# A change to a kernel

A Trainium2 kernel in raw Bass for eight cores. Each change is traced through the code before it is run; then its result is given, and at the end why.

## The inputs

From the reference program:

~~~python
D_MODEL = 1024
BATCH = 8
SEQ = 4096
DEPTH = 4
DEC_BATCH = 8
DEC_SEQ = 64
PAST_LEN = 2048
CHUNK = 64
D_MIX = D_MODEL
D_CONV = D_MIX // 2
D_POOL = D_MIX - D_CONV
CONV_WIDTH = 31
POOL_WINDOWS = (2, 4, 8, 16)
N_POOL_GROUPS = len(POOL_WINDOWS)
POOL_GROUP = D_POOL // N_POOL_GROUPS
MAX_POOL = max(POOL_WINDOWS)
D_FF = 4 * D_MODEL
PLE_DIM = 256
EPS = 1e-6
kernel_name = "hybrid_conv_pool_stream_step"
def setup_inputs(seed: int = 0) -> dict:
    key = jax.random.key(seed)
    ks = jax.random.split(key, 24)
    f32 = jnp.float32
    nrm = lambda k, s, sc: (jax.random.normal(k, s, f32) * sc).astype(f32)
    return {
        "x_prompt": nrm(ks[0], (BATCH, SEQ, D_MODEL), 1.0),
        "x_sample": nrm(ks[1], (DEC_BATCH, DEC_SEQ, D_MODEL), 1.0),
        "p_prompt": nrm(ks[2], (DEPTH, BATCH, SEQ, PLE_DIM), 1.0),
        "p_sample": nrm(ks[3], (DEPTH, DEC_BATCH, DEC_SEQ, PLE_DIM), 1.0),
        "cache_conv": nrm(ks[4], (DEPTH, DEC_BATCH, CONV_WIDTH - 1, D_CONV), 1.0),
        "cache_pool": nrm(ks[5], (DEPTH, DEC_BATCH, MAX_POOL - 1, D_POOL), 1.0),
        "w_in": nrm(ks[6], (DEPTH, D_MODEL, 2 * D_CONV + D_POOL), D_MODEL ** -0.5),
        "conv_w": nrm(ks[7], (DEPTH, CONV_WIDTH, D_CONV), CONV_WIDTH ** -0.5),
        "conv_b": nrm(ks[8], (DEPTH, D_CONV), 0.02),
        "ln_g": 1.0 + nrm(ks[9], (DEPTH, D_CONV), 0.05),
        "ln_b": nrm(ks[10], (DEPTH, D_CONV), 0.02),
        "pool_w": nrm(ks[11], (DEPTH, N_POOL_GROUPS, POOL_GROUP, POOL_GROUP), POOL_GROUP ** -0.5),
        "pool_scale": 1.0 + nrm(ks[12], (DEPTH, D_POOL), 0.05),
        "w_out": nrm(ks[13], (DEPTH, D_MIX, D_MODEL), D_MIX ** -0.5),
        "g_mix": 1.0 + nrm(ks[14], (DEPTH, D_MODEL), 0.05),
        "g_ffn": 1.0 + nrm(ks[15], (DEPTH, D_MODEL), 0.05),
        "g_ple": 1.0 + nrm(ks[16], (DEPTH, D_MODEL), 0.05),
        "w_ff1": nrm(ks[17], (DEPTH, D_MODEL, D_FF), D_MODEL ** -0.5),
        "w_ff2": nrm(ks[18], (DEPTH, D_FF, D_MODEL), D_FF ** -0.5),
        "w_ple": nrm(ks[19], (DEPTH, PLE_DIM, D_MODEL), PLE_DIM ** -0.5),
        "w_gate": nrm(ks[20], (DEPTH, D_MODEL, D_MODEL), D_MODEL ** -0.5),
        "g_final": 1.0 + nrm(ks[21], (D_MODEL,), 0.05),
    }
~~~

## The kernel

This version passes the check below. Parts that the changes do not touch are left out, as marked.

~~~python
import collections
import contextlib
import itertools
import numpy as np
import concourse.bass as bass
import concourse.mybir as mybir
from concourse.bass_utils import run_bass_kernel_spmd
F32 = mybir.dt.float32
BF16 = mybir.dt.bfloat16
ALU = mybir.AluOpType
AF = mybir.ActivationFunctionType
AX = mybir.AxisListType
NCORES = 8
D = 1024
KD = D // 128
SEQ = 4096
DEC = 64
DEPTH = 4
# ... lines 19 to 22 left out
T = 512
NTILE = SEQ // T
UW = 2048
POOL_W = (2, 4, 8, 16)
P = 8
N = T // P
NS = DEC // P
NG = 32
CH = 16
NK = 5
NX = NK * P
SW = 8 * NX * CH
NV = 3 * KD + 4 * 3
C_GMIX, C_GFFN, C_GPLE, C_LG, C_LB, C_PS = 0, 8, 16, 24, 28, 32
C_GFIN = DEPTH * NV
NCOL = C_GFIN + KD
U_W, U_O, U_F1, U_F2, U_G, U_P, NU = 0, 6, 10, 26, 42, 46, 47
CV = ((0, 6), (6, 4), (10, 4), (14, 4), (18, 4), (22, 4), (26, 4), (30, 4), (34, 4), (38, 4), (42, 5))
NI = NTILE * DEPTH
ITEMS = [(t, l) for l in range(DEPTH) for t in range(NTILE)]
INDEX = {it: i for i, it in enumerate(ITEMS)}
FIRST = [min(i for i in range(NI) if ITEMS[i][1] == l) for l in range(DEPTH)]
LEAVES = [i + 2 >= NI or ITEMS[i + 2][0] != ITEMS[i][0] for i in range(NI)]
# ... lines 46 to 51 left out
CV_SLOT = {}
for l_ in range(1, DEPTH):
    for n_ in range(NCV):
        CV_SLOT[32 * (FIRST[l_ - 1] + 1) + n_ * 32 * (FIRST[l_] - FIRST[l_ - 1] - 2) // NCV] = (l_, n_)
class Plan:
    def __init__(self, kind):
        self.kind = kind
        self.sg, self.g, self.sy, self.xq, self.sm = 0, (3, 4), -1, (), 6
        self.w, self.c, self.ln, self.q, self.si, self.o, self.sf = (8, 9, 10), (11, 12, 14, 15), 16, 20, 21, (22, 23), 25
        if kind in ("first", "fresh", "result"):
            self.xq, self.sm = (5, 6, 7, 8), 9
            self.w, self.c, self.ln, self.q, self.si, self.o, self.sf = (11, 12, 13), (14, 15, 17, 18), 19, 23, 24, (25, 26), 28
        if kind == "result":
            self.sy, self.xq, self.sm = 6, (7, 8, 8, 9), 10
            self.w, self.c, self.ln, self.q, self.si, self.o, self.sf = (12, 13, 14), (15, 16, 18, 19), 20, 24, 25, (26, 27), 29
class Steps:
# ... lines 68 to 72 left out
    def at(self, l, name):
        if name in self.last:
            return len(self.names) * DEPTH + self.last.index(name) + 1
        return len(self.names) * l + self.names.index(name) + 1
# ... lines 77 to 84 left out
def plan_of(j):
    if j < 1:
        return Plan("first")
    if layer_of(j - 1) == DEPTH - 1:
        return Plan("result")
    return Plan("fresh" if LEAVES[j - 1] else "normal")
def x_loads(i):
    return sum(1 for k in range(i % 2, i + 1, 2) if k < 2 or LEAVES[k - 2])
def results(i):
    return sum(1 for k in range(i + 1) if ITEMS[k][1] == DEPTH - 1)
def sample_mix(j):
    return FIRST.index(j + 1) if j + 1 in FIRST else None
def sample_gate(j):
    return FIRST.index(j - 1) if j - 1 in FIRST else None
def sample_ff(j):
    return FIRST.index(j) if j in FIRST else None
def build_program():
    nc = bass.Bass("TRN2", target_bir_lowering=False)
    def din(name, shape):
        return nc.dram_tensor(name, list(shape), F32, kind="ExternalInput").ap()
    def dout(name, shape):
        return nc.dram_tensor(name, list(shape), F32, kind="ExternalOutput").ap()
    def dscratch(name, shape):
        return nc.dram_tensor(name, list(shape), BF16, kind="Internal").ap()
    xp = din("xp", [NTILE, KD, 128, T]); xs = din("xs", [128, KD * DEC])
    pp = din("pp", [DEPTH, NTILE, 2, 128, T]); psm = din("psm", [DEPTH, 2, 128, DEC])
    cc = din("cc", [DEPTH, 128, NG * 4]); cpl = din("cpl", [DEPTH, 128, 4 * P * 2])
    tabd = din("tabd", [128, NCOL]); cbd = din("cbd", [128, DEPTH * NG])
    wall = din("wall", [DEPTH, NU, 128, UW]); cw = din("cw", [DEPTH, 4, 128, 8 * NX])
    pwall = din("pwall", [DEPTH, 128, 512])
    yp = dout("yp", [NTILE, KD, 128, T]); ys = dout("ys", [128, KD * DEC])
# ... lines 116 to 119 left out
    xb = nc.dram_tensor("xb", [NTILE, KD, 128, T], F32, kind="Internal").ap()
    with contextlib.ExitStack() as st:
# ... lines 122 to 125 left out
        x = [sb("x%d" % s, [128, KD, T], F32) for s in range(2)]
        h = [sb("h%d" % s, [128, KD, T], BF16) for s in range(2)]
# ... lines 128 to 133 left out
        taps = sb("taps", [128, 8 * NX], F32); mask = sb("mask", [128, CH], F32)
        pt = sb("pt", [128, 2, T], BF16)
        c2 = sb("c2", [128, NG, 4 + N], BF16)
        cv = sb("cv", [128, 4, T], F32)
        cvg = cv.reshape([128, 8, 4, N])
        X = sb("X", [128, 4, T], F32)
        cb = X.bitcast(BF16).reshape([128, 8 * T])[:, 0:NG * (4 + N)].rearrange("p (q n) -> p q n", n=4 + N)
        cbm = cb.rearrange("p (b m) n -> p b m n", m=4)
        Xa = X.reshape([128, P, 4, N])
# ... lines 143 to 150 left out
        tab = sb("tab", [128, NCOL], F32); cbt = sb("cbt", [128, DEPTH * NG], F32)
# ... lines 152 to 157 left out
        xS = sb("xS", [128, KD, DEC], F32); hS = sb("hS", [128, KD, DEC], BF16)
        hidS = sb("hidS", [128, 32, DEC], BF16); sqS = sb("sqS", [128, KD, DEC], BF16)
        rS = sb("rS", [128, DEC], F32); tS = sb("tS", [128, KD, DEC], F32)
        hfS = hidS.bitcast(F32).reshape([128, 1024])
# ... lines 162 to 164 left out
        c2S = hidS.reshape([128, 2048])[:, 1664:2048].rearrange("p (g n) -> p g n", n=4 + NS)
        lqS = sqS.bitcast(F32).reshape([128, NG, NS])
        cS = tS.bitcast(BF16).reshape([128, 1024])[:, 512:896].rearrange("p (q n) -> p q n", n=4 + NS)
# ... lines 168 to 175 left out
        setup = sem("setup"); ready = sem("ready"); dset = sem("dset"); gset = sem("gset")
        cvd = [[sem("cvd%d_%d" % (a, g)) for g in range(len(CV))] for a in range(2)]
        tpl = sem("tpl"); dSm = sem("dSm"); cvp = [sem("cvp%d" % a) for a in range(2)]
# ... lines 179 to 184 left out
        xl = [[sem("xl%d%d" % (s, i)) for i in range(2)] for s in range(2)]
# ... lines 186 to 200 left out
        tp = Steps(sPE, "st_m ln q st_f st_g ple", ("st_y",))
# ... lines 202 to 205 left out
        def tcol(l, base, k):
            c = C_GFIN + k if l is None else l * NV + base + k
            return tab[:, c:c + 1]
        def tcols(l, base, n, w):
            c = C_GFIN if l is None else l * NV + base
            return tab[:, c:c + n].rearrange("p (k o) -> p k o", o=1).to_broadcast([128, n, w])
        def over(t2, n, w):
            return t2.rearrange("p (o n) -> p o n", o=1).to_broadcast([128, n, w])
# ... lines 214 to 219 left out
        def mx_base(j):
            return {-1: 0, 0: 10, NI: 20 + 14 * (NI - 2) + 4}.get(j, 20 + 14 * (j - 1))
# ... lines 222 to 228 left out
        for j in range(-1, NI + 1):
            if j >= 1:
                MX += [(j - 1, U_G + q, pG, 16 * (j - 1) + 4 * (q + 1)) for q in range(4)]
            if j + 1 < NI:
# ... lines 233 to 243 left out
        FF_AT = load_counts([n // 32 for n in range(32 * NI)], NF)
        MX_AT = load_counts([u[0] for u in MX], NM)
        SM_AT = [sum(1 for k in range(n % 2, n + 1, 2) if k // 4 not in FIRST) for n in range(4 * NI)]
        ONE_AT = load_counts(range(NI), 1)
        def stored(e, sems, n):
            e.wait_ge(sems[n % len(sems)], 16 * (n // len(sems) + 1))
        def copied(e, i, u):
            l = layer_of(i)
            if l and i == FIRST[l]:
# ... lines 253 to 264 left out
        def load_mx(e, n):
            i, u = MX[n][0:2]
            if n >= NM and MX[n - NM][0] == 0:
                stored(e, wmx, MX0.index(n - NM))
            if i == 1:
                stored(e, wmx, [MX[k][1] for k in MX0].index(u))
# ... lines 271 to 273 left out
        def load_sm(e, n):
            i, m = divmod(n, 4)
            l = layer_of(i)
            if (n - 2) // 4 in FIRST:
                matrix_stored(e, l, (n - 2) % 4)
            if i - 1 in FIRST:
# ... lines 280 to 283 left out
        def load_wpl(e, i):
# ... lines 285 to 287 left out
            if l and i == FIRST[l]:
# ... lines 289 to 295 left out
        def used_units(j, f):
            p = plan_of(j)
            used = []
            if j >= 1 and f in p.g:
                used += [mx_gate(j, 2 * p.g.index(f) + q) for q in range(2)]
            if j + 1 < NI and f in p.w:
                used += [mx_w(j, 2 * p.w.index(f) + q) for q in range(2)]
# ... lines 303 to 308 stand in the diff
                u = (U_F1 if f < 16 else U_F2 - 16) + f
                e.wait_ge(ffl[0][f % NF], 16 * FF_AT[f][1])
                e.dma_start(out=wb[0, u], in_=ffr[f % NF][:, :]).then_inc(wff[f % NF], 16)
            for n in used_units(j, f):
                if MX[n][0] == 0:
                    e.wait_ge(mxl[0][n % NM], 16 * MX_AT[n][1])
                    e.dma_start(out=wb[0, MX[n][1]], in_=mxr[n % NM][:, :]).then_inc(wmx[MX0.index(n) % NM], 16)
            if j + 1 in FIRST:
                l = layer_of(j + 1)
                for m in range(4):
# ... lines 319 to 328 stand in the diff
            if j == 1 and f == p.g[0]:
                e.wait_ge(pll[0], 16)
                e.dma_start(out=wb[0, U_P], in_=plw[:, :]).then_inc(wpe, 16)
        def loads(e, j, f, mine):
            p = plan_of(j)
            if 0 <= j < NI:
                n = 32 * j + f
                if n + NF < 32 * NI and mine((n + NF) // 32):
                    e.wait_ge(pF, 40 * j + 2 * f + 2 if f < 16 else 40 * j + 33 + (f - 16) // 2)
                    load_ff(e, n + NF)
            for n in used_units(j, f):
# ... lines 340 to 347 stand in the diff
            if j in FIRST and f == 2 and mine(j + 1):
                for m in range(2):
                    e.wait_ge(pC, 4 * j + 3 + m)
                    load_sm(e, 4 * (j + 1) + m)
            if 1 <= j < NI and f == p.g[1] + 1 and mine(j):
# ... lines 353 to 356 left out
            if j + 2 < NI and f == p.q and mine(j + 2):
# ... lines 358 to 361 left out
        def col2(w, k, mm):
            return w[:, k * 256 + mm * 128:k * 256 + mm * 128 + 128]
        def mixbank(j, q):
            return bkM[(44 * (j + 1) + q) % 3]
        def mixbank_free(e, j, q):
            jp, qp = divmod(44 * (j + 1) + q - 3, 44)
            jp -= 1
            if jp < -1 or (qp < 16 and jp < 1) or (qp >= 16 and jp + 1 >= NI):
# ... lines 370 to 372 left out
            elif qp < 24:
                e.wait_ge(dC if qp % 2 else aGl, 4 * (jp + 1) + (qp - 16) // 2 + 1)
            elif qp < 28:
                e.wait_ge(aU, 4 * (jp + 1) + qp - 24 + 1)
            elif qp < 32:
                e.wait_ge(dCv, 4 * (jp + 1) + qp - 28 + 1)
            elif qp < 36:
# ... lines 380 to 390 left out
        def pe(e):
# ... lines 392 to 394 left out
            def stat_s(l, kind):
                e.wait_ge(sACT, ta.at(l, "sq_" + kind))
                for k in range(KD):
                    inst = e.matmul(bkS[:, 0:DEC], lhsT=ones_d[:, :], rhs=sqS[:, k, :], start=k == 0, stop=k == KD - 1)
                tp.mark(inst, l, "st_" + kind)
            def ff1(j, f):
# ... lines 401 to 405 left out
                for mm in range(2):
                    o = 2 * f + mm
                    bk = bkF[(40 * j + o) % 3]
                    ffbank_free(e, 40 * j + o)
                    for k in range(KD):
                        if o == 0:
                            e.wait_ge(dH["f"], 8 * j + k + 1)
                        inst = e.matmul(bk[:, 0:T], lhsT=col2(w, k, mm), rhs=h[s][:, k, :], start=k == 0, stop=k == KD - 1)
                    if ls is not None:
                        if o == 0:
                            e.wait_ge(sDVE, td.at(ls, "h_f"))
                        elif o % 8 == 0:
                            e.wait_ge(sACT, ta.at(ls, "r%d" % (o // 8 - 1)))
                        oo = (o % 8) * DEC
                        for k in range(KD):
                            inst = e.matmul(bkS[:, oo:oo + DEC], lhsT=col2(w, k, mm), rhs=hS[:, k, :], start=k == 0, stop=k == KD - 1)
# ... lines 422 to 445 left out
            def gate(j, m):
# ... lines 447 to 449 left out
                q, mm = m // 2, m % 2
                n = mx_gate(j, q)
                w = mxr[n % NM]
                if mm == 0:
# ... lines 454 to 456 left out
                for k in range(KD):
                    if m == 0:
                        e.wait_ge(dH["g"], 8 * i + k + 1)
                    inst = e.matmul(bk[:, 0:T], lhsT=col2(w, k, mm), rhs=h[s][:, k, :], start=k == 0, stop=k == KD - 1)
                inst.then_inc(pG, 1)
                if ls is not None:
                    if m == 0:
                        e.wait_ge(sDVE, td.at(ls, "h_g"))
                    for k in range(KD):
                        e.matmul(bkS[:, m * DEC:(m + 1) * DEC], lhsT=col2(w, k, mm), rhs=hS[:, k, :], start=k == 0, stop=k == KD - 1)
# ... lines 467 to 471 left out
                for k in range(2):
                    inst = e.matmul(bk[:, 0:T], lhsT=plw[:, k * D + m * 128:k * D + (m + 1) * 128], rhs=pt[:, k, :],
                                    start=k == 0, stop=k == 1)
                inst.then_inc(pG, 1)
            def ple_s(l):
                e.wait_ge(spl, 16 * (l + 1))
                e.wait_ge(sACT, ta.at(l, "tt"))
                for m in range(KD):
# ... lines 480 to 483 left out
            def w_in(j, idx):
# ... lines 485 to 489 left out
                mm = idx % 2
                if mm == 0:
# ... lines 492 to 494 left out
                for k in range(KD):
                    if idx == 0:
                        e.wait_ge(dH["m"], 8 * i + k + 1)
                    inst = e.matmul(bk[:, 0:T], lhsT=col2(w, k, mm), rhs=h[s][:, k, :], start=k == 0, stop=k == KD - 1)
                if ls is not None:
                    if idx == 0:
                        e.wait_ge(sDVE, td.at(ls, "h_m"))
                    elif idx == 8:
                        e.wait_ge(sDVE, td.at(ls, "tl"))
                    oo = (idx % 2) * 256 + (idx // 2) * DEC if idx < 8 else (idx - 8) * DEC
                    for k in range(KD):
                        inst = e.matmul(bkS[:, oo:oo + DEC], lhsT=col2(w, k, mm), rhs=hS[:, k, :], start=k == 0, stop=k == KD - 1)
                inst.then_inc(pW, 1)
            def conv(j, m):
# ... lines 509 to 512 left out
                if i in FIRST:
                    e.wait_ge(dSm, 2 * (4 * layer_of(i) + m + 1))
# ... lines 515 to 520 left out
                for g in range(8):
                    for k in range(NK):
                        c0 = g * NX * CH + P * (NK - 1 - k) * CH
                        inst = e.matmul(bk[:, g * N:(g + 1) * N], lhsT=w[:, c0:c0 + 128], rhs=c2[:, 4 * g + m, k:k + N],
                                        start=k == 0, stop=k == NK - 1)
                if ls is not None:
# ... lines 527 to 529 left out
                    for g in range(8):
                        for k in range(NK):
                            c0 = g * NX * CH + P * (NK - 1 - k) * CH
# ... lines 533 to 536 left out
            def ln_stat(j):
# ... lines 538 to 545 left out
                inst.then_inc(pL, 1)
                if ls is not None:
                    e.wait_ge(sDVE, td.at(ls, "sc"))
# ... lines 549 to 565 stand in the diff
                                        start=True, stop=True)
                    tp.mark(inst, ls, "q")
            def w_out(j, m):
# ... lines 569 to 573 left out
                mm = m % 2
                if mm == 0:
# ... lines 576 to 580 left out
                for kk, k in enumerate((4, 5, 6, 7, 0, 1, 2, 3)):
                    if m == 0 and k < 4:
                        e.wait_ge(aSi, 4 * i + k + 1)
                    inst = e.matmul(bk[:, 0:T], lhsT=col2(w, k, mm), rhs=h[s][:, k, :], start=kk == 0, stop=kk == 7)
                if ls is not None:
# ... lines 586 to 588 left out
                    for kk, k in enumerate((4, 5, 6, 7, 0, 1, 2, 3)):
                        inst = e.matmul(bkS[:, m * DEC:(m + 1) * DEC], lhsT=col2(w, k, mm), rhs=hS[:, k, :], start=kk == 0, stop=kk == 7)
                inst.then_inc(pO, 1)
            e.wait_ge(ready, 2)
            for j in range(-1, NI + 1):
                p = plan_of(j)
                mix = j + 1 < NI
                for f in range(32):
                    if 0 <= j < NI:
# ... lines 598 to 601 left out
                    if j >= 1:
                        if f == p.sg:
                            e.wait_ge(aR["f"], 2 * min(j + 1, NI))
# ... lines 605 to 607 left out
                        if f in p.g:
                            for m in range(4):
                                gate(j, 4 * p.g.index(f) + m)
# ... lines 611 to 616 left out
                    if mix:
                        if f == p.sm:
                            if p.kind == "result":
# ... lines 620 to 623 left out
                        if f in p.w:
                            for q in range(4):
                                w_in(j, 4 * p.w.index(f) + q)
                        if f in p.c:
# ... lines 628 to 635 stand in the diff
                        if f == p.sf:
                            stat("f", j + 1, sq0[3])
                            if sample_mix(j) is not None:
                                stat_s(sample_mix(j), "f")
        def act(e):
            def square(kind, n, k, src):
                acc, sq = (acc1, sq1) if kind == "g" else (acc0, sq0)
                nb = len(sq)
                if k > nb:
                    e.wait_ge(gA[kind], 7 * n + k - nb)
                e.activation(out=acc[:, :] if k == 0 else sq[k % nb][:, :], in_=src, func=AF.Square).then_inc(aQ[kind], 1)
# ... lines 647 to 653 left out
                ta.mark(e.activation(out=sqS[:, :, :], in_=xS[:, :, :], func=AF.Square), l, "sq_" + kind)
            def root_s(l, kind):
                e.wait_ge(sPE, tp.at(l, "st_" + kind))
# ... lines 657 to 665 stand in the diff
                        g = o // 8
                        ta.mark(e.activation(out=hidS[:, 8 * g:8 * g + 8, :], in_=phases(bkS[:, 0:512], DEC), func=AF.Relu), ls, "r%d" % g)
            def gate(j, m):
# ... lines 669 to 673 left out
            def gate_square(j, k):
                i = j - 1
                if layer_of(i) < DEPTH - 1 and LEAVES[i]:
                    return
                e.wait_ge(dXG, 8 * i + k + 1)
                if layer_of(i) == DEPTH - 1:
# ... lines 680 to 685 stand in the diff
                if m == 3:
                    e.wait_ge(dC, 4 * i + 1)
                e.activation(out=tg[m % 3][:, :], in_=mixbank(j, 16 + 2 * m)[:, 0:T], func=AF.Tanh, scale=0.5).then_inc(aGl, 1)
            def halos(j):
# ... lines 690 to 695 left out
                if ti == 0:
                    z = zero.rearrange("p (a b) -> p a b", b=1)
                    e.activation(out=cb[:, :, 0:4], in_=z.to_broadcast([128, NG, 4]), func=AF.Copy).then_inc(aHc, 1)
                    e.activation(out=ub[:, :, :, 0:2], in_=zero.rearrange("p (a b c) -> p a b c", b=1, c=1).to_broadcast([128, 4, P, 2]),
# ... lines 700 to 723 left out
            def ln_square(j, m):
                i = j + 1
                e.wait_ge(dCv, 4 * i + m + 1)
# ... lines 727 to 732 stand in the diff
                e.wait_ge(dV, 2 * i + 2)
                e.activation(out=rs[:, :], in_=m2[:, :], func=AF.Ln).then_inc(aLr, 1)
                e.wait_ge(aLr, 2 * i + 1)
                e.activation(out=rs[:, :], in_=rs[:, :], func=AF.Exp, scale=-0.5).then_inc(aLr, 1)
            def ln_root_s(l):
                e.wait_ge(sPE, tp.at(l, "ln"))
# ... lines 739 to 755 left out
            def mix_s(l):
                i = FIRST[l]
# ... lines 758 to 765 left out
            def u_evict_s(l):
                e.wait_ge(pW, 12 * FIRST[l] + 12)
                ta.mark(e.activation(out=ubS[:, :, :, 2:2 + NS], in_=bkS[:, 0:256].rearrange("p (m a n) -> p m a n", m=4, n=NS),
                                     func=AF.Copy), l, "u")
                e.wait_ge(sACT, ta.at(l, "u"))
                if l:
# ... lines 772 to 778 stand in the diff
                for f in range(32):
                    if j >= 1 and f == 0:
# ... lines 781 to 787 stand in the diff
                            square_s(sample_gate(j), "g")
                    if 0 <= j < NI and f >= 18 and f % 2 == 0:
                        k = (f - 18) // 2
                        e.wait_ge(dF, 8 * j + k + 1)
                        square("g", j, k, x[j % 2][:, k, :])
                    if j >= 1:
# ... lines 794 to 817 left out
                        if f == p.sy:
                            root("y", results(j - 1) - 1)
                            if sample_gate(j) is not None:
# ... lines 821 to 830 stand in the diff
                            ls = sample_mix(j)
                            if ls is not None:
# ... lines 833 to 840 left out
                        if f in p.w:
                            q = p.w.index(f)
# ... lines 843 to 857 left out
                        if f in p.c:
                            ln_square(j, p.c.index(f))
# ... lines 860 to 864 left out
                                ta.mark(e.activation(out=lqS[:, :, :], in_=cvS[:, :, :], func=AF.Square), ls, "lq")
                        if f == p.ln:
# ... lines 867 to 874 stand in the diff
                                silu(j, m)
                            if sample_mix(j) is not None:
                                ls = sample_mix(j)
                                e.wait_ge(sxm, 128 * (ls + 1))
                                for m in range(4):
                                    ta.mark(e.activation(out=phases(hS[:, m, :], NS), in_=XS[:, :, m, :], func=AF.Silu, bias=tcol(ls, C_LB, m),
                                                         scale=tcol(ls, C_LG, m)), ls, "si%d" % m)
                        if f in p.o:
                            for m in range(4):
                                k = 4 * p.o.index(f) + m
                                e.wait_ge(dXO, 8 * i + k + 1)
                                square("f", i, k, x[i % 2][:, k, :])
# ... lines 887 to 893 left out
        def dve(e):
            def scale_rows(kind, n, s, l, gbase):
                r = r0
                e.wait_ge(aR[kind], 2 * n + 2)
                for k in range(KD):
                    e.scalar_tensor_tensor(out=ybuf(k) if kind == "y" else h[s][:, k, :], in0=ybuf(k) if kind == "y" else x[s][:, k, :],
                                           scalar=tcol(l, gbase, k), in1=r[:, :], op0=ALU.mult, op1=ALU.mult).then_inc(dH[kind], 1)
            def scale_rows_s(l, kind, gl, gbase):
                e.wait_ge(sACT, ta.at(l, "ex_" + kind))
                td.mark(e.tensor_tensor(out=tS[:, :, :], in0=xS[:, :, :], in1=tcols(gl, gbase, KD, DEC), op=ALU.mult), l, "t_" + kind)
                e.wait_ge(sDVE, td.at(l, "t_" + kind))
                if kind == "y":
                    td.mark(e.tensor_tensor(out=xS[:, :, :], in0=tS[:, :, :], in1=over(rS[:, :], KD, DEC), op=ALU.mult), l, "y")
                else:
                    td.mark(e.tensor_tensor(out=hS[:, :, :], in0=tS[:, :, :], in1=over(rS[:, :], KD, DEC), op=ALU.mult), l, "h_" + kind)
# ... lines 909 to 956 left out
            def conv_evict(j, m):
# ... lines 958 to 962 left out
                bias = cbt[:, l * NG:(l + 1) * NG].rearrange("p (g m) -> p g m", m=4)[:, :, m:m + 1].to_broadcast([128, 8, N])
# ... lines 964 to 970 left out
                e.tensor_tensor(out=sq0[0][:, :] if m == 3 else tg[1][:, :], in0=tg[1][:, :],
                                in1=(tg[2], acc0, r0)[m - 1][:, :], op=ALU.add).then_inc(dL2, 1)
# ... lines 973 to 986 stand in the diff
                i = j + 1
                hv = phases(h[i % 2][:, 4 + g, :], N)
# ... lines 989 to 992 left out
                if tile_of(i) == 0:
                    n = 4 * layer_of(i) + GORD.index(g)
# ... lines 995 to 1007 left out
            def conv_evict_s(l):
                e.wait_ge(pC, 4 * FIRST[l] + 4)
                bias = cbt[:, l * NG:(l + 1) * NG].rearrange("p (g o) -> p g o", o=1).to_broadcast([128, NG, NS])
# ... lines 1011 to 1056 left out
            e.tensor_reduce(out=mask[:, :], in_=tg[1][:, 0:128].rearrange("p (b c) -> p c b", c=CH), axis=AX.X, op=ALU.add).then_inc(dset, 1)
            e.memset(zero[:, :], 0.0).then_inc(ready, 1)
            e.wait_ge(dset, 6 + 1 + 3 + 7 + 15 + 1)
            e.wait_ge(setup, 32)
            for j in range(-1, NI + 1):
                p = plan_of(j)
                mix = j + 1 < NI
                for f in range(32):
                    if 0 <= j < NI and 1 <= f <= 16:
                        hid_square(j, f - 1)
                    if 0 <= j < NI and f >= 17 and f % 2 == 1:
# ... lines 1068 to 1071 left out
                    if j >= 1:
# ... lines 1073 to 1076 left out
                        if f in p.g:
                            for m in range(4):
                                gate(j, 4 * p.g.index(f) + m)
# ... lines 1080 to 1091 left out
                    if mix:
# ... lines 1093 to 1099 left out
                        if f in p.w[0:2]:
                            glu(j, 2 * p.w.index(f))
                            glu(j, 2 * p.w.index(f) + 1)
                            if f == p.w[1] and ls is not None:
                                glu_s(ls)
# ... lines 1105 to 1117 stand in the diff
                                ln_apply_s(ls)
                                for g in GORD:
                                    pool_diff_s(ls, g)
# ... lines 1121 to 1124 left out
                        if f in p.o:
                            for m in range(4):
                                out_add(j, 4 * p.o.index(f) + m)
# ... lines 1128 to 1134 left out
        def pool(e):
# ... lines 1136 to 1196 left out
            def convert(l, n):
                if n == 6:
                    e.dma_start(out=pwb[l], in_=pwall[l]).then_inc(cvp[l % 2], 16)
                    return
                u = n if n < 6 else n - 1
                g = [a for a, (u0, c) in enumerate(CV) if u0 <= u < u0 + c][0]
                e.dma_start(out=wb[l, u], in_=wall[l, u]).then_inc(cvd[l % 2][g], 16)
# ... lines 1204 to 1209 left out
            v = ones_b.rearrange("p (a c) -> p a c", c=CH)
            e.wait_ge(gset, 3)
            e.affine_select(out=v, in_=v, compare_op=ALU.is_ge, fill=0.0, base=0, pattern=[[-CH, P], [0, CH]],
                            channel_multiplier=1).then_inc(gset, 1)
            e.wait_ge(gset, 4)
            e.affine_select(out=v, in_=v, compare_op=ALU.is_ge, fill=0.0, base=CH - 1, pattern=[[CH, P], [0, CH]],
# ... lines 1216 to 1223 left out
            for hh in range(2):
                e.wait_ge(xl[0][hh], 16)
            load_wpl(e, 0)
            for j in range(-1, NI + 1):
                p = plan_of(j)
                mix = j + 1 < NI
# ... lines 1230 to 1244 stand in the diff
                        add("g", j, (f - 18) // 2)
                    if j >= 1:
                        kind, n = ("y", results(j - 1) - 1) if layer_of(j - 1) == DEPTH - 1 else ("m", j + 1)
# ... lines 1248 to 1256 left out
                        if f == 8 and j < NI:
                            e.wait_ge(pG, 16 * j)
                            e.dma_start(out=pt[:, :, :], in_=pp[layer_of(j), tile_of(j)].rearrange("k p t -> p k t")).then_inc(ptl, 16)
# ... lines 1260 to 1263 left out
                    if mix:
                        if f in p.xq:
                            for k in [k for k in range(KD) if p.xq[k // 2] == f]:
# ... lines 1267 to 1280 left out
                        if f == p.ln:
# ... lines 1282 to 1287 left out
                                sample_windows(sample_mix(j))
                        if f in p.o:
                            for m in range(4):
# ... lines 1291 to 1296 stand in the diff
                if l:
                    e.wait_ge(yst[hh], 16 * OUT_AT[INDEX[(ti, l - 1)]])
                src = xb if l else xp
                e.dma_start(out=x[i % 2][:, 4 * hh:4 * hh + 4, :],
                            in_=src[ti][4 * hh:4 * hh + 4].rearrange("k p t -> p k t")).then_inc(xl[i % 2][hh], 16)
            def store_x(i, hh):
# ... lines 1303 to 1312 stand in the diff
            for j in range(-1, NI + 1):
                p = plan_of(j)
                mix = j + 1 < NI
# ... lines 1316 to 1322 stand in the diff
                    if j >= 1 and LEAVES[j - 1] and f in p.g:
                        hh = p.g.index(f)
                        e.wait_ge(dXG, 8 * (j - 1) + 4 * hh + 4)
                        if mix:
# ... lines 1327 to 1337 left out
                    if mix:
                        l = layer_of(i)
                        ls = sample_mix(j)
                        if f == p.w[1]:
                            e.wait_ge(aHc, i + 1)
                            e.wait_ge(dC, 4 * i + 4)
                            for b in range(P):
                                e.dma_start(out=c2[CH * b:CH * (b + 1), :, :], in_=cb[:, 4 * b:4 * b + 4, :]).then_inc(cmv, 16)
                            if ls is not None:
                                e.wait_ge(sACT, ta.at(ls, "hc"))
                                e.wait_ge(sDVE, td.at(ls, "c"))
                                for b in range(P):
                                    e.dma_start(out=c2S[CH * b:CH * (b + 1), :, :],
# ... lines 1351 to 1366 left out
                        if f == p.ln + 1:
                            e.wait_ge(dMu, 2 * i + 2)
                            e.wait_ge(gMu, 2 * i + 2)
                            for a in range(P):
                                e.dma_start(out=Xa[:, a, :, :], in_=cv[CH * a:CH * (a + 1), :, :]).then_inc(xmv, 16)
                            if ls is not None:
                                e.wait_ge(sDVE, td.at(ls, "mu"))
                                for a in range(P):
                                    e.dma_start(out=XS[:, a, :, :],
                                                in_=cvS[CH * a:CH * (a + 1), :, :]).then_inc(sxm, 16)
# ... lines 1377 to 1389 left out
def lay_tokens(a, n):
    s = a.shape
    t = s[-2] // (P * n)
    a = a.reshape(s[:-2] + (t, n, P, s[-1]))
    k = len(s) - 2
    return a.transpose(tuple(range(k)) + (k, k + 3, k + 2, k + 1)).reshape(s[:-2] + (t, s[-1], P * n))
def inputs(x_prompt, x_sample, p_prompt, p_sample, cache_conv, cache_pool, w_in, conv_w, conv_b,
           ln_g, ln_b, pool_w, pool_scale, w_out, g_mix, g_ffn, g_ple, w_ff1, w_ff2, w_ple, w_gate, g_final):
    f = lambda a: np.ascontiguousarray(np.asarray(a, dtype=np.float32))
    tab = np.zeros((128, NCOL), np.float32)
    for l in range(DEPTH):
        for (v, base, nk) in ((g_mix, C_GMIX, KD), (g_ffn, C_GFFN, KD), (g_ple, C_GPLE, KD),
                              (ln_g, C_LG, 4), (ln_b, C_LB, 4), (pool_scale, C_PS, 4)):
            tab[:, l * NV + base:l * NV + base + nk] = f(v[l]).reshape(nk, 128).T
    tab[:, C_GFIN:C_GFIN + KD] = f(g_final).reshape(KD, 128).T
    cbl = f(conv_b).reshape(DEPTH, 4, CH, 8).transpose(2, 0, 3, 1).reshape(CH, DEPTH * NG)
    cwl = np.zeros((DEPTH, P, CH, 4, 8, NX), np.float32)
    wt = f(conv_w).reshape(DEPTH, CW, 4, CH, 8).transpose(0, 3, 2, 4, 1)
    for b in range(P):
        for x_ in range(NX):
            j = x_ + b - 9
            if 0 <= j < CW:
                cwl[:, b, :, :, :, NX - 1 - x_] = wt[..., j]
    cwl = cwl.transpose(0, 3, 1, 2, 4, 5).reshape(DEPTH, 4, 128, 8 * NX)
    win, wo, w1, w2, wg, wp = f(w_in), f(w_out), f(w_ff1), f(w_ff2), f(w_gate), f(w_ple)
    def cols(w):
        return w.reshape(DEPTH, KD, 128, 256).transpose(0, 2, 1, 3).reshape(DEPTH, 128, UW)
# ... lines 1417 to 1420 left out
    for m in range(8):
        for half in range(2):
            b = w2[:, 2048 * half:2048 * half + 2048, 128 * m:128 * m + 128]
            units.append(b.reshape(DEPTH, 16, 128, 128).transpose(0, 2, 1, 3).reshape(DEPTH, 128, UW))
    units += [cols(wg[:, :, 256 * q:256 * q + 256]) for q in range(4)]
    units.append(wp.reshape(DEPTH, 2, 128, D).transpose(0, 2, 1, 3).reshape(DEPTH, 128, UW))
    wall = np.stack(units, 1)
    shared = {"wall": np.ascontiguousarray(wall), "cw": np.ascontiguousarray(cwl), "tabd": tab,
              "cbd": np.ascontiguousarray(np.tile(cbl, (P, 1))),
              "pwall": f(f(pool_w).transpose(0, 2, 1, 3)).reshape(DEPTH, 128, 512)}
    in_maps = []
    for i in range(NCORES):
        m = dict(shared)
        m["xp"] = f(lay_tokens(f(x_prompt[i]), N)).reshape(NTILE, KD, 128, T)
        m["xs"] = f(lay_tokens(f(x_sample[i]), NS).reshape(KD, 128, DEC).transpose(1, 0, 2)).reshape(128, KD * DEC)
        m["pp"] = f(lay_tokens(f(p_prompt[:, i]), N)).reshape(DEPTH, NTILE, 2, 128, T)
        m["psm"] = f(lay_tokens(f(p_sample[:, i]), NS)).reshape(DEPTH, 2, 128, DEC)
        c = np.zeros((DEPTH, 32, DC), np.float32)
        c[:, 2:] = f(cache_conv[:, i])
        m["cc"] = f(c.reshape(DEPTH, 4, P, 4, CH, 8).transpose(0, 4, 5, 3, 2, 1)).reshape(DEPTH, 128, NG * 4)
        u = np.zeros((DEPTH, 16, DC), np.float32)
        u[:, 1:] = f(cache_pool[:, i])
        m["cpl"] = f(u.reshape(DEPTH, 2, P, 4, 128).transpose(0, 4, 3, 2, 1)).reshape(DEPTH, 128, 4 * P * 2)
        in_maps.append(m)
    return in_maps
def outputs(r):
    def back(a, n):
        t = a.size // (D * P * n)
        return a.reshape(t, D, P, n).transpose(0, 3, 2, 1).reshape(t * P * n, D)
    def hist(a, n, skip):
        return a.reshape(DEPTH, 128, 4, P, n).transpose(0, 4, 3, 2, 1).reshape(DEPTH, P * n, DC)[:, skip:]
    ncore = len(r)
    y_prompt = np.stack([back(r[i]["yp"], N) for i in range(ncore)], 0)
    y_sample = np.stack([back(np.ascontiguousarray(r[i]["ys"].reshape(128, KD, DEC).transpose(1, 0, 2)), NS) for i in range(ncore)], 0)
# ... lines 1455 to 1458 left out
    return tuple(a.astype(np.float32) for a in (y_prompt, y_sample, n_cp, n_pp, n_cs, n_ps))
# ... lines 1460 to 1466 left out
~~~

## The check

Each version is built for the chip and then run in the instruction-level simulator with its race detector on. The run must end, and the outputs must be finite and agree with the reference within bounds. A version can fail by a data race, a semaphore race, a deadlock, NaN or inf, wrong values, a read of memory that it has not written, or a refusal by the build. The simulator fills memory that was never written with NaN and refuses most reads of bytes that still belong to an earlier tile.

## Change 1, to the kernel above

~~~diff
--- before.py
+++ after.py
@@ -303,6 +303,16 @@
             if j + 1 < NI and f in p.o:
                 used += [mx_o(j, 2 * p.o.index(f) + q) for q in range(2)]
             return used
+        def taps_of(l, m):
+            return pt.bitcast(F32).reshape([128, T])[:, 0:8 * NX] if l == 0 and m % 2 else taps
+        def taps_there(e, l, m):
+            e.wait_ge(tpl, 16 * (4 * l + m + 1 if l else 2 * (m // 2) + 2))
+        def load_taps(e, l, m):
+            if l == 0 and m >= 2:
+                e.wait_ge(dSm, 2 * (m - 1))
+            elif l:
+                e.wait_ge(dSm, 2 * (4 * l + m))
+            e.dma_start(out=taps_of(l, m)[:, :], in_=cw[l, m]).then_inc(tpl, 16)
         def write_back(e, j, f):
             p = plan_of(j)
             if j == 0:
@@ -319,10 +329,8 @@
                     if f == (9, 10, p.c[2], p.c[3])[m]:
                         e.wait_ge(dSm, 2 * (4 * l + m + 1))
                         e.dma_start(out=swb[l, m], in_=smr[m % 2][:, :]).then_inc(wsm[m % 2], 16)
-                    if f == (0, 6, 9, p.c[1] + 1)[m]:
-                        if 4 * l + m >= 1:
-                            e.wait_ge(dSm, 2 * (4 * l + m))
-                        e.dma_start(out=taps[:, :], in_=cw[l, m]).then_inc(tpl, 16)
+                    if f == ((0, 6, 9, p.c[1] + 1) if l else (-1, -1, 0, 0))[m]:
+                        load_taps(e, l, m)
             if j == -1 and f == p.q:
                 e.wait_ge(wpll[0], 16)
                 e.dma_start(out=pwb[0], in_=wpl[:, :]).then_inc(wpw, 16)
@@ -340,8 +348,8 @@
                 if n + NM < len(MX) and mine(MX[n + NM][0]):
                     e.wait_ge(MX[n][2], MX[n][3])
                     load_mx(e, n + NM)
-            if j + 1 < NI and f in p.c:
-                n = 4 * (j + 1) + p.c.index(f)
+            if j + 1 < NI and f in p.c[0:2] + (29, 31):
+                n = 4 * (j + 1) + (p.c[0:2] + (29, 31)).index(f)
                 if n + 2 < 4 * NI and mine((n + 2) // 4) and (n + 2) // 4 not in FIRST and n // 4 not in FIRST:
                     e.wait_ge(pC, n + 1)
                     load_sm(e, n + 2)
@@ -549,17 +557,17 @@
                     e.matmul(bkS[:, 256:256 + NS], lhsT=ones_b[:, :], rhs=s12S[:, 0:NS], start=True, stop=True)
                     inst = e.matmul(bkS[:, 264:264 + NS], lhsT=ones_b[:, :], rhs=s12S[:, NS:2 * NS], start=True, stop=True)
                     tp.mark(inst, ls, "ln")
-            def pool_mm(j):
+            def pool_mm(j, groups):
                 i = j + 1
                 s = i % 2
                 ls = sample_mix(j)
                 e.wait_ge(wpll[ONE_AT[i][0]], 16 * ONE_AT[i][1])
                 e.wait_ge(dPd, 4 * i + 4)
-                for g in range(4):
+                for g in groups:
                     bk = mixbank(j, 32 + g)
                     mixbank_free(e, j, 32 + g)
                     e.matmul(bk[:, 0:T], lhsT=wpl[:, g * 128:(g + 1) * 128], rhs=h[s][:, 4 + g, :], start=True, stop=True).then_inc(pQ, 1)
-                if ls is not None:
+                if ls is not None and 3 in groups:
                     e.wait_ge(sDVE, td.at(ls, "d0"))
                     for g in range(4):
                         inst = e.matmul(bkS[:, g * DEC:(g + 1) * DEC], lhsT=wpl[:, g * 128:(g + 1) * 128], rhs=hS[:, 4 + g, :],
@@ -628,8 +636,8 @@
                             conv(j, p.c.index(f))
                         if f == p.ln:
                             ln_stat(j)
-                        if f == p.q:
-                            pool_mm(j)
+                        if f in (p.q - 1, p.q):
+                            pool_mm(j, (0, 1) if f < p.q else (2, 3))
                         if f in p.o:
                             for m in range(4):
                                 w_out(j, 4 * p.o.index(f) + m)
@@ -657,9 +665,9 @@
                 ta.mark(e.activation(out=rS[:, :], in_=bkS[:, 0:DEC], func=AF.Ln, bias=epsb[:, 0:1]), l, "ln_" + kind)
                 e.wait_ge(sACT, ta.at(l, "ln_" + kind))
                 ta.mark(e.activation(out=rS[:, :], in_=rS[:, :], func=AF.Exp, scale=-0.5), l, "ex_" + kind)
-            def relu(j, f):
+            def relu(j, f, mms):
                 ls = sample_ff(j)
-                for o in (2 * f, 2 * f + 1):
+                for o in [2 * f + mm for mm in mms]:
                     e.wait_ge(pF, 40 * j + o + 1)
                     e.activation(out=hid[:, o, :], in_=bkF[(40 * j + o) % 3][:, 0:T], func=AF.Relu).then_inc(aRl, 1)
                     if ls is not None and o % 8 == 7:
@@ -680,6 +688,12 @@
                     square("y", results(i) - 1, k, ybuf(k))
                 elif not LEAVES[i]:
                     square("m", j + 1, k, x[i % 2][:, k, :])
+            def loaded_squares(j, f):
+                i = j + 1
+                p = plan_of(j)
+                for k in [k for k in range(KD) if p.xq[k // 2] == f]:
+                    e.wait_ge(xl[i % 2][k // 4], 16 * x_loads(i))
+                    square("m", i, k, x[i % 2][:, k, :])
             def glu(j, m):
                 i = j + 1
                 e.wait_ge(pW, 12 * i + 2 * m + 1)
@@ -727,6 +741,8 @@
                 e.activation(out=phases((tg[1], tg[2], acc0, r0)[m][:, :], N), in_=conv_out(m), func=AF.Square).then_inc(aLq, 1)
             def ln_root(j):
                 i = j + 1
+                if i == 0:
+                    e.wait_ge(setup, 32)
                 e.wait_ge(pL, i + 1)
                 e.activation(out=mn[:, :], in_=bkT[:, 0:N], func=AF.Copy).then_inc(aLm, 1)
                 e.activation(out=m2[:, :], in_=bkT[:, 0:N], func=AF.Square).then_inc(aLm, 1)
@@ -772,7 +788,6 @@
                     e.wait_ge(sso, 16 * l)
                 ta.mark(e.activation(out=hoS[:, :, :, :], in_=ubS[:, :, :, NS:NS + 2], func=AF.Copy), l, "su")
             e.wait_ge(ready, 2)
-            e.wait_ge(setup, 32)
             for j in range(-1, NI + 1):
                 p = plan_of(j)
                 mix = j + 1 < NI
@@ -781,7 +796,10 @@
                         e.wait_ge(dF, 8 * (j - 1) + 8)
                         square("g", j - 1, 7, x[(j - 1) % 2][:, 7, :])
                     if 0 <= j < NI and f < 16:
-                        relu(j, f)
+                        relu(j, f, (0,))
+                        if mix and f in p.xq[2:]:
+                            loaded_squares(j, f)
+                        relu(j, f, (1,))
                     if j >= 1 and f == 0:
                         if sample_gate(j) is not None:
                             e.wait_ge(sDVE, td.at(sample_gate(j), "xf"))
@@ -821,10 +839,8 @@
                                 root_s(DEPTH - 1, "y")
                     if mix:
                         i = j + 1
-                        if f in p.xq:
-                            for k in [k for k in range(KD) if p.xq[k // 2] == f]:
-                                e.wait_ge(xl[i % 2][k // 4], 16 * x_loads(i))
-                                square("m", i, k, x[i % 2][:, k, :])
+                        if f in (p.xq if j < 0 else p.xq[:2]):
+                            loaded_squares(j, f)
                         if f == p.sm:
                             if p.kind == "result":
                                 e.wait_ge(dH["y"], 8 * results(j - 1))
@@ -867,8 +883,8 @@
                             ln_root(j)
                             if sample_mix(j) is not None:
                                 ln_root_s(sample_mix(j))
-                        if f == p.q:
-                            for g in range(4):
+                        if f in (p.q - 1, p.q):
+                            for g in (0, 1) if f < p.q else (2, 3):
                                 pool_evict(j, g)
                         if f == p.si:
                             for m in range(4):
@@ -973,14 +989,14 @@
             def build(j, m):
                 i = j + 1
                 l = layer_of(i)
-                e.wait_ge(tpl, 16 * (4 * l + m + 1))
+                taps_there(e, l, m)
                 if 4 * i + m >= 2:
                     e.wait_ge(pC, 4 * i + m - 1)
                 if m >= 2:
                     matrix_stored(e, l, m - 2)
                 for hf in range(2):
                     e.tensor_tensor(out=smr[m % 2][:, hf * SW // 2:(hf + 1) * SW // 2].rearrange("p (y c) -> p y c", c=CH),
-                                    in0=taps[:, hf * 4 * NX:(hf + 1) * 4 * NX].rearrange("p (y o) -> p y o", o=1).to_broadcast([128, 4 * NX, CH]),
+                                    in0=taps_of(l, m)[:, hf * 4 * NX:(hf + 1) * 4 * NX].rearrange("p (y o) -> p y o", o=1).to_broadcast([128, 4 * NX, CH]),
                                     in1=mask[:, :].rearrange("p (o c) -> p o c", o=1).to_broadcast([128, 4 * NX, CH]),
                                     op=ALU.mult).then_inc(dSm, 1)
             def pool_diff(j, g):
@@ -1105,13 +1121,17 @@
                         if f in p.c:
                             m = p.c.index(f)
                             conv_evict(j, m)
+                            if i == 0 and m < 2:
+                                build(j, m + 2)
                             if m:
                                 ln_sum(j, m)
                             pool_diff(j, GORD[m])
                             if m == 3 and ls is not None:
                                 conv_evict_s(ls)
-                        if i in FIRST and f in (5, 7, p.c[1], p.c[1] + 1):
-                            build(j, (5, 7, p.c[1], p.c[1] + 1).index(f))
+                        if i in FIRST and f in (5, 7):
+                            build(j, (5, 7).index(f))
+                        if i in FIRST and i and f in (p.c[1], p.c[1] + 1):
+                            build(j, 2 + f - p.c[1])
                         if f == p.ln:
                             ln_apply(j)
                             if ls is not None:
@@ -1230,15 +1250,13 @@
                 i = j + 1
                 for f in range(32):
                     loads(e, j, f, lambda n: n < 1)
-                    if j == -1 and f == p.c[3]:
+                    if j == -1 and f == p.c[0]:
                         for n in range(NF):
                             load_ff(e, n)
                     if j == 0 and f == 2:
                         load_plw(e, 0)
                         e.dma_start(out=pt[:, :, :], in_=pp[0, 0].rearrange("k p t -> p k t")).then_inc(ptl, 16)
                         e.dma_start(out=pS[:, :, :], in_=psm[0].rearrange("k p t -> p k t")).then_inc(spl, 16)
-                    if 32 * j + f in CV_SLOT:
-                        convert(*CV_SLOT[32 * j + f])
                     if j >= 1 and f == 0:
                         add("g", j - 1, 7)
                     if 0 <= j < NI and f >= 20 and f % 2 == 0:
@@ -1291,6 +1309,8 @@
                                 k = 4 * p.o.index(f) + m
                                 if k:
                                     add("f", i, k)
+                    if 32 * j + f in CV_SLOT:
+                        convert(*CV_SLOT[32 * j + f])
         def sp(e):
             def load_x(i, hh):
                 ti, l = ITEMS[i]
@@ -1303,10 +1323,12 @@
                 dst = yp if layer_of(i) == DEPTH - 1 else xb
                 e.dma_start(out=dst[tile_of(i)][4 * hh:4 * hh + 4].rearrange("k p t -> p k t"),
                             in_=(cv, X)[hh][:, :, :]).then_inc(yst[hh], 16)
+            for m in range(2):
+                load_taps(e, 0, m)
+            e.dma_start(out=tab[:, :], in_=tabd[:, :]).then_inc(setup, 16)
+            e.dma_start(out=cbt[:, :], in_=cbd[:, :]).then_inc(setup, 16)
             for hh in range(2):
                 load_x(0, hh)
-            e.dma_start(out=tab[:, :], in_=tabd[:, :]).then_inc(setup, 16)
-            e.dma_start(out=cbt[:, :], in_=cbd[:, :]).then_inc(setup, 16)
             e.dma_start(out=xS.rearrange("p k n -> p (k n)"), in_=xs[:, :]).then_inc(sxl, 16)
             e.dma_start(out=hcS[:, :], in_=cc[0]).then_inc(shc, 16)
             e.dma_start(out=huS.rearrange("p m a n -> p (m a n)"), in_=cpl[0]).then_inc(shu, 16)
@@ -1316,7 +1338,7 @@
                 i = j + 1
                 for f in range(32):
                     write_back(e, j, f)
-                    if j == -1 and f == p.ln:
+                    if j == -1 and f == p.si:
                         for hh in range(2):
                             load_x(1, hh)
                     loads(e, j, f, lambda n: n >= 1)
~~~

### Trace

1. The hunks, in order.
 - New `taps_of`, `taps_there`, `load_taps`: layer 0's odd m use `pt` viewed as F32 in place of `taps`; semaphores `tpl`, `dSm`.
 - `write_back`: taps loads for l = 0 move to f = 0 (m = 2, 3).
 - `loads`: `smr` loads at `p.c[0:2] + (29, 31)`.
 - PE `pool_mm` is split into groups (0, 1) at `p.q - 1` and (2, 3) at `p.q`; ACT's `pool_evict` likewise (mix banks 32..35, `pQ`).
 - ACT `relu` takes `mms`; new `loaded_squares` (`xl`, `sq0`, `acc0`, `aQ["m"]`).
 - `ln_root` waits `setup` for i = 0; ACT's opening wait goes.
 - The two `xq` call sites change.
 - DVE `build` uses the new helpers; for i = 0, builds 2 and 3 follow conv_evict 0 and 1.
 - Pool: `load_ff` is issued at `p.c[0]`, `convert` at frame end.
 - SP: taps 0 and 1 are issued first, tab/cbt before x, and `load_x(1)` at `p.si`.

2. Taps counts. SP issues (0,0) into `taps` and (0,1) into `pt`, both on `tpl`. Two DMAs in flight share one semaphore, and the Trainium skill's DMA page warns that a partial total does not say which has landed. Is a partial total ever used? `taps_there` gives 16*(2*0+2) = 32 for m = 0, 1 and 64 for m = 2, 3, so both of a pair are awaited in full. Loads 2 and 3 wait `dSm` >= 2 and >= 4, that is, builds 0 and 1 have finished reading. No third increment can reach the 32 early, because load 2 needs build 0, which needs the 32. Layer 1, m = 0: the load waits dSm >= 8 and the build waits 16*5 = 80, with 64 in all from layer 0. The counts agree.

3. Can SP's block at j = -1, f = 0 deadlock? It waits dSm >= 4, from DVE's builds at f = 5 and 7. Those need `tpl` 32 and DVE's opening waits (`setup` 32, `dset`), and SP issued those DMAs before its loop. The "first" plan has `sm` = 9, so x scaling lies after both builds. Builds 2 and 3 at f = 14, 15 need pC >= 1 and 2 and the swb stores SP issues at f = 9, 10. Conv 2 is at f = 17. No cycle appears.

4. `pt` holds 2*512*2 = 2048 bytes per partition and 320 F32 take 1280, so it fits, and `bitcast(...).reshape(...)` has the form used for `X`. Does the later `pp` load into `pt` (Pool, j = 0, f = 2) overtake build 3's read? Conv 3 of item 0 waits `dSm` >= 2*(4*0+3+1) = 8. It leads through `pC`, conv_evict and the mix chain to out_add (`dXO`) and the "f" squares. Pool's `add("f", ...)` at `p.o` = 25, 26 of j = -1 consumes those squares before j = 0. The body of `add` is left out, but its product is those squares, so the order holds as far as printed lines show.

5. `smr` loads. Normal order for one item is n = 4(j+1)+0..3, loading n+2, with `pC` >= n+1. Indices 2 and 3 now come at f = 29, 31, still before the next frame's `p.c[0]` (11 at the earliest), where conv m = 0 needs the first of them. The sequence of loads is unchanged, so the `SM_AT` counts keep their meaning.

6. `pool_mm` split. For "fresh", `p.q` = 23: groups 0, 1 at f = 22, after ln at 19 and c[3] = 18. The wait `dPd >= 4 * i + 4` covers all four diffs. Banks follow 44*(j+1)+32+g in unchanged order, since nothing else uses the mix banks between frames 22 and 23. The sample matmuls run only with 3 in `groups`, as before. ACT's evictions take groups in the same order, and f = 22 has no relu. This closes.

7. `setup` on ACT. Who on ACT reads `tab` first? `pool_evict` at `p.q - 1` = 22 does, before `silu` at `p.si` = 24 and the sample Silu, all after `ln_root` at f = 19, which waits 32. Work after `w_in` also depends on `dH`, produced by DVE after its own `setup` wait. The hidden ACT lines before that cannot be checked, but `root_s` uses `epsb`. The removal is covered.

8. The `xq` call sites, with real numbers. The relu branch runs for `0 <= j < NI and f < 16`:
 `if mix and f in p.xq[2:]: loaded_squares(j, f)`
 and later
 `if f in (p.xq if j < 0 else p.xq[:2]): loaded_squares(j, f)`.
 `loaded_squares` selects every k with `p.xq[k // 2] == f`.
 - j = -1: the relu branch does not run, and `p.xq` = (5, 6, 7, 8) gives two k per frame. Each once.
 - j = 0 and "fresh": xq[:2] = (5, 6), xq[2:] = (7, 8), disjoint. k = 0,1 | 2,3 | 4,5 | 6,7. Each once.
 - "result": `self.xq` = (7, 8, 8, 9). xq[:2] = (7, 8) and xq[2:] = (8, 9). Frame 8 is in both.

9. Does "result" meet a mix frame? `ITEMS` runs layer by layer, so layer 3 is items 24..31. `plan_of(j)` is "result" when layer_of(j - 1) = 3, that is j >= 25. `mix` needs j + 1 < 32. So j = 25..30 qualify, and `0 <= j < NI` holds in each. For j = 25 the item is i = 26.
 - f = 7: late site, k = 0, 1.
 - f = 8: inside relu, k = 2, 3, 4, 5; then the late site runs k = 2, 3, 4, 5 again.
 - f = 9: inside relu, k = 6, 7.
 Twelve squares are issued where eight belong. The `xl` wait is already met, so nothing stops the repeat.

10. What the repeat touches. In `square`, "m" takes `acc0, sq0`; `sq0[3]` exists, so nb >= 4. The repeated k = 2 has `k > nb` false, hence no `gA` wait, and writes `sq0[2]`. Pool's add of k = 2 is released by the first k = 2 increment of `aQ["m"]` and reads `sq0[2]`. Is that read ordered before the second write? With nb = 4 the only ACT wait in between is the first k = 5 asking gA >= 7n+1, which covers the first add (k = 1) only, not k = 2; a larger nb asks for less. The repeats k = 3 and 4 also write without a wait. The repeated write and Pool's read are on different engines with no semaphore between them: a data race.

11. Does the miscount reach further? `aQ["m"]` gains 4 extra for item 26, so a Pool wait meant for k = 6 can be met by a repeated square before k = 6 is written. That is another unordered access to `sq0`, and wrong sums would follow. Extra increments only release waits early, so a hang is not what comes first.

12. Remaining places: `convert` at frame end keeps its own sequence of slots; `load_ff` at `p.c[0]` and `load_x(1)` at `p.si` of j = -1 still precede their consumers in j = 0. `relu` keeps o = 2f then 2f+1, so `o % 8 == 7` still falls last. No fault shows there.

13. Weighing. The early frames and the `pt` sharing hold by their waits. The certain fault is frame 8 of j = 25: xq's repeated 8 lets both call sites run, and ACT rewrites `sq0` slots that Pool is reading with nothing to order them. Wrong values would also follow, but the race detector should meet the unordered write first. The forecast is a data race.

Verdict before the run: it fails with a data race (chance of passing: 4 in 100).

### Result

The version failed with a data race.

~~~text
RaceCondition: Single-core race (core 0)
WRITE(sqm2) without proper synchronization with prior op READ(sqm2) which is Pool instruction #1484, but this WRITE is only synchronized with Pool instructions through #1482.
Prior Instruction I-57884 :  PL TensorTensor out=[dt.float32@acc0_set:[[512, 128], [1, 512]]] in=[dt.float32@acc0_set:[[512, 128], [1, 512]], dt.bfloat16@sqm2_set:[[512, 128], [1, 512]]] op=AluOpType.add  update:S[gAm]++1
Current Instruction I-45707 : ACT Activation out=[dt.bfloat16@sqm2_set:[[512, 128], [1, 512]]] in=[dt.float32@x0_set+1024:[[4096, 128], [1, 512]], 0, 1, 0] func=ActivationFunctionType.Square  update:S[aQm]++1
~~~

## Trying a fix

Steps 9 and 10 found this: `x0_set+1024` is `x[0][:, 2, :]`, k = 2 of an even item such as 26. ACT's repeat rewrites `sqm2`, likely `sq0[2]`, read by Pool #1484, but is ordered only through #1482. Frame 8 must run one site and keep k ascending.

~~~diff
--- before.py
+++ after.py
@@ -798,5 +798,5 @@
                     if 0 <= j < NI and f < 16:
                         relu(j, f, (0,))
-                        if mix and f in p.xq[2:]:
+                        if mix and f in p.xq[2:] and f not in p.xq[:2]:
                             loaded_squares(j, f)
                         relu(j, f, (1,))
~~~

For the "result" plan, frames 7 and 8 now use only the late site, with k = 0, 1 and then 2 to 5; frame 9 runs k = 6, 7 between the two relus. That makes eight squares in ascending order. The other plans keep their sites. The new exposure is frame 9, where relu o = 19 waits behind `gA` for k = 6 and 7. Pool's adds for those counts need only squares already issued. A second fault in a left-out line remains possible. Chance of passing: 89 in 100.

The patched version passed the check.

The pass confirms the cause and the one patched line; the patched version was not run on a chip. It cures the repeat without adding a wait, and gives up the early place of k = 4 and 5 in "result" frames. "Frame 8 must run one site" is too strong: k = 2, 3 between the relus and k = 4, 5 late would also ascend. That Pool's adds "need only squares already issued" guessed at the left-out body of `add`.

## Why change 1 failed

The rule that decides the case is the detector's: a rewrite of a buffer has to be ordered after the other engine's read of it. Before the change, one call site ran each k once, and `if k > nb:` put a wait on Pool's adds before a slot was reused within one item. That condition guards reuse only if no k repeats.

The reported rewrite stores the same square again. A chip would still be harmed, likely: four extra `aQ["m"]` counts per item can release Pool before k = 6 is written. Pool's wait is left out; the Trainium skill's overview calls unsynchronised access a real hazard.

The trace in hindsight. The forecast was right. Steps 8 to 10 decided it. One phrase of step 10 is false: the first k = 5's wait is not "the only ACT wait in between", since the `xl` waits and the `pF` wait of `relu(j, f, (1,))` also stand there; neither counts Pool's adds, so the conclusion holds. Step 4 rests on the left-out body of `add`, step 7 on left-out ACT lines, and step 11 on Pool's unseen wait on `aQ`. The patched version passes with the taps, `setup`, `smr`, `pool_mm` and `convert` changes kept, which settles the doubts of steps 2 to 7 and 12 for the check. The miscount of step 11 came from the same repeat and is absent from the patched version.

To carry over. Where one call site keyed on a frame table is split into two slices of that table, check every table for a value that stands in both slices, and count how often each index then runs and increments its semaphore.
